# A change to a kernel

A Trainium2 kernel in raw Bass. Each change is traced through the code before it is run; then its result is given, and at the end why.

## The inputs

From the reference program:

~~~python
D_MODEL = 1024
BATCH = 1
SEQ = 128
DEPTH = 4
DEC_BATCH = 1
DEC_SEQ = 128
PAST_LEN = 128
GRID_W = 64
N_MIXERS = 3
N_A = (DEPTH + 2) // 3
N_B = (DEPTH + 1) // 3
N_C = DEPTH // 3
NORM_EPS = 1e-6
D_FF = 256 * ((8 * D_MODEL // 3 + 255) // 256)
FFN_CONV = 3
ML_D_IN = 2 * D_MODEL
ML_HEADS = 4
ML_DK = ML_D_IN // (2 * ML_HEADS)
ML_DV = ML_D_IN // ML_HEADS
ML_CONV = 3
ML_CHUNK = 128
HEAD_DIM = 64
SWA_HEADS = D_MODEL // HEAD_DIM
SWA_KV = SWA_HEADS // 4
SWA_WINDOW = 128
Q_BLOCK = 128
ROPE_BASE = 10000.0
NA_HEADS = D_MODEL // HEAD_DIM
NA_KH = 8
NA_KW = 16
NEG_INF = -1e30
kernel_name = 'hybrid_mlstm_swa_natten_diffusion_step'
~~~

The reference program's inputs, by name, type and shape:

~~~text
x_prompt: float32 [1, 128, 1024]
x_sample: float32 [1, 128, 1024]
state_mlstm_C: float32 [1, 2, 2, 4, 256, 512]
state_mlstm_n: float32 [1, 2, 2, 4, 256]
state_mlstm_m: float32 [1, 2, 2, 4]
cache_swa_k: float32 [1, 1, 4, 128, 64]
cache_swa_v: float32 [1, 1, 4, 128, 64]
cache_na_k: float32 [1, 1, 16, 128, 64]
cache_na_v: float32 [1, 1, 16, 128, 64]
c: float32 [1, 1024]
c_ctx: float32 [1024]
ada_w: float32 [4, 1024, 6144]
ada_b: float32 [4, 6144]
norm_w: float32 [4, 2, 1024]
final_norm_w: float32 [1024]
ffn_w_up: float32 [4, 1024, 5632]
ffn_conv_w: float32 [4, 3, 5632]
ffn_conv_b: float32 [4, 5632]
ffn_w_down: float32 [4, 2816, 1024]
ml_w_up: float32 [2, 1024, 4096]
ml_conv_w: float32 [2, 3, 2048]
ml_conv_b: float32 [2, 2048]
ml_w_qk: float32 [2, 2048, 2048]
ml_w_v: float32 [2, 2048, 2048]
ml_w_gate: float32 [2, 2048, 16]
ml_b_gate: float32 [2, 16]
ml_norm_w: float32 [2, 2048]
ml_skip: float32 [2, 2048]
ml_w_down: float32 [2, 2048, 1024]
swa_w_qkv: float32 [1, 1024, 1536]
swa_sink: float32 [1, 16]
swa_w_o: float32 [1, 1024, 1024]
na_w_qkv: float32 [1, 1024, 3072]
na_rpb: float32 [1, 16, 15, 31]
na_w_o: float32 [1, 1024, 1024]
~~~

## The kernel

This version passes the check below. Parts that the changes do not touch are left out, as marked.

~~~python
import math
import numpy as np
import concourse.bass as bass
import concourse.mybir as mybir
F32 = mybir.dt.float32
F32R = mybir.dt.float32r
ALU = mybir.AluOpType
ACT = mybir.ActivationFunctionType
AX_X = mybir.AxisListType.X
P = 128
D = 1024
DEPTH = 4
T = 128
NS = 2
TOK = NS * T
KD = D // P
# ... lines 17 to 19 left out
DIN = 2 * D
KI = DIN // P
# ... lines 22 to 25 left out
NH = D // HD
# ... lines 27 to 41 left out
_SMALL = [("ident", 128), ("mask_f", 128), ("mask_b", 128), ("na_mask", 128), ("ones", 1), ("cos", 64),
          ("sin", 64), ("ffn_conv_w", DEPTH * 3 * FB), ("ffn_conv_b", DEPTH * FB), ("norm_w", DEPTH * 2 * KD),
          ("ml_conv_w", 2 * 3 * KI), ("ml_conv_b", 2 * KI), ("ml_norm_w", 2 * KI), ("ml_skip", 2 * KI),
          ("n0", 2 * 16), ("m0", 2), ("b_gate", 2), ("sink", NH), ("final_w", KD), ("cond", 2 * KD), ("ada_c", 2 * KD)]
COL = {}
_at = 0
for _name, _n in _SMALL:
# ... lines 49 to 60 stand in the diff
WIDE = [r for r in range(2 * DEPTH) if r % 2 or MIXER[r // 2] == "mlstm"]
def stream_order():
    order = []
    adas = iter([("ada", i, g) for i in range(DEPTH) for g in range(ADA_TILES)
                 if (i, g // ADA_PHASE) != (COLUMN_LAYER, 1)])
    def fill(count):
        order.extend(next(adas) for _ in range(count))
# ... lines 68 to 130 left out
def chunked(w, k0, nk, c0, nc):
    return w[k0 * P:(k0 + nk) * P, c0:c0 + nc].reshape(nk, P, nc).transpose(1, 0, 2).reshape(P, nk * nc)
def unit(u, nk):
    if nk == KD and u < 4 * nk:
        half, rest = divmod(u, 2 * nk)
# ... lines 136 to 144 stand in the diff
        pair, k, rest = unit(u, w.shape[0] // P)
        o = 2 * pair + rest
        out.append(w[k * P:(k + 1) * P, o * P:(o + 1) * P])
    return np.concatenate(out, 1)
def host_tile(tile, w):
# ... lines 150 to 246 left out
def build(nc, io):
    base = (nc.sbuf_base + 63) // 64 * 64
    KB = 1024
    def sb(name, cols, dt, at, rows=P):
# ... lines 251 to 255 left out
    H = sb("H", 2 * KD * TOK, F32R, 72 * KB)
    rA, rB, rX, rT, rW = 88 * KB, 120 * KB, 152 * KB, 168 * KB, 184 * KB
    A = sb("A", 2 * KI * TOK, F32R, rA)
    A_hi, A_lo = A[:, 0:KI * TOK], A[:, KI * TOK:2 * KI * TOK]
    A_both = A[:, :].rearrange("p (e k t) -> p k e t", e=2, t=TOK)
    B = sb("B", 2 * KI * TOK, F32R, rB)
    B_hi, B_lo = B[:, 0:KI * TOK], B[:, KI * TOK:2 * KI * TOK]
    B_both = B[:, :].rearrange("p (e k t) -> p k e t", e=2, t=TOK)
    XCS = sb("XCS", KI * TOK, F32, rX)
# ... lines 265 to 277 left out
    xa = sb("xa", KD * TOK, F32, rT)
    hf = [sb(f"hf{b}", 2 * TOK, F32, rT + 8 * KB + 2 * KB * b) for b in range(2)]
# ... lines 280 to 294 left out
    wide = [sb(f"wide{b}", 2 * T, F32, rW + 4 * KB + KB * b) for b in range(2)]
# ... lines 296 to 313 left out
    bias = sb("bias", NH * T, F32, rX + 8 * KB)
    yrow = sb("yrow", NS * D, F32, rA + 8 * KB)
    at = 192 * KB
# ... lines 317 to 325 left out
    coef_b = small_sb("coef_b", KD * NS)
    coef_g = [small_sb(f"coef_g{v}", KD * NS) for v in range(2)]
# ... lines 328 to 353 left out
    ACC, UP, ADA_PS, MISC = ps[0:4], ps[4:6], ps[6], ps[7]
# ... lines 355 to 360 left out
    def v3(ap, b):
        return ap.rearrange("p (a b) -> p a b", b=b)
    def halves(u):
        return UPS[u % 3][:, :].rearrange("p (b e t) -> p b e t", e=2, t=TOK)
    def beside(t, g, e):
        return t[:, g * 1024:(g + 1) * 1024].rearrange("p (k e t) -> p k e t", e=2, t=TOK)[:, :, e]
# ... lines 367 to 373 stand in the diff
        rows_kept bc_even bc_odd arg_done e_done em_done qs_done p_done den_mm den_done qs2_done qs_hi_done qs_lo_done pt_done var_done
        root_done hn_done ht_mm hc_done kw_done cn_mm cn_evac n_mm n_evac c_landed n_landed m_done m_landed
        z_silu z_mul z_hi z_lo
        up_hi up_sum tg_done cg_half cg_done tv_done cv_half cv_done sg_done gt_done ghi_done glo_done
        cache_landed bias_landed row_a row_d row_k row_v roped tq_mm tq_a tq_d tk_mm tk_a tk_d kv_landed
        s_mm nm_done exp_done esink_in esink_done rsum_done pn_done pt_mm pt_a pt_d o_mm o_hi o_lo
        xa_done yt_mm yrow_a yrow_d y_landed""".split()
    S = {n: nc.alloc_semaphore(n) for n in names}
# ... lines 382 to 385 left out
    def split_hi(act, n, halves=(0, 1)):
# ... lines 387 to 390 left out
        for h in halves:
            m = 2 * n + h
            if m >= SPL:
                act.wait_ge(S["half_used"], m - SPL + 1)
            act.activation(spl_hi[m % SPL][:, :], raw[r % RAW][:, h * HALF:(h + 1) * HALF],
                           ACT.Copy).then_inc(S["hi_done"], 1)
    def split_lo(dve, n, halves=(0, 1)):
# ... lines 398 to 400 left out
        for h in halves:
            m = 2 * n + h
            dve.wait_ge(S["hi_done"], m + 1)
            dve.tensor_tensor(spl_lo[m % SPL][:, :], raw[r % RAW][:, h * HALF:(h + 1) * HALF],
                              spl_hi[m % SPL][:, :].bitcast(F32), ALU.subtract).then_inc(S["lo_done"], 1)
    def tile_used(eng, n):
        eng.wait_ge(S["half_used"], 2 * n + 2)
    def pair_used(eng, n0, nk, pair):
        eng.wait_ge(S["half_used"], 2 * n0 + -(-pair_end(pair, nk) // 8))
    def ends_pair(nk, t):
        return [p for p in range(4) if -(-pair_end(p, nk) // 16) == t + 1]
    def o_column(k):
        g = k // 2
        return 512 * (2 * (g % 2) + g // 2) + TOK * (k % 2)
# ... lines 415 to 420 stand in the diff
    def y_columns(s, g):
        return yrow[:, s * D + g * TOK:s * D + (g + 1) * TOK]
    class Link:
        def __init__(self, eng, name):
            self.eng, self.sem, self.n = eng, S[name], 0
        def __call__(self, ins):
            ins.then_inc(self.sem, 1)
# ... lines 428 to 430 left out
    with nc.Block() as block:
        @block.sync
        def _(sp):
# ... lines 434 to 455 left out
            sp.dma_start(io["y_prompt"][0, :, 0:512], yrow[:, 0:512]).then_inc(S["y_landed"], 16)
            sp.wait_ge(S["yrow_d"], 2)
            sp.dma_start(io["y_prompt"][0, :, 512:D], yrow[:, 512:D]).then_inc(S["y_landed"], 16)
            sp.wait_ge(S["yrow_d"], 4)
# ... lines 460 to 472 stand in the diff
                            x_hi, x_lo = chunk(k0 + 4 * h + k)
                            out = bank[:, b * TOK:(b + 1) * TOK]
                            st = first and h == 0 and b == 0 and k == 0
                            en = last and h == 1 and b == 1 and k == 3
                            pe.matmul(out, w_hi, x_hi, start=st, stop=False, skip_group_check=True)
                            pe.matmul(out, w_hi, x_lo, start=False, stop=False, skip_group_check=True)
                            mm = pe.matmul(out, w_lo, x_hi, start=False, stop=en, skip_group_check=True)
                    mm.then_inc(S["half_used"], 1)
            def queries_keys(n, k0, banks):
                for h in range(2):
                    m = 2 * n + h
                    pe.wait_ge(S["lo_done"], m + 1)
                    for k in range(4):
                        kk = k0 + 4 * h + k
                        blocks = [slice(k * 256 + b * P, k * 256 + b * P + P) for b in range(2)]
                        for b, c in enumerate(blocks):
                            pe.matmul(v3(banks[b][:, :], TOK), spl_hi[m % SPL][:, c], B_both[:, kk], start=kk == 0, stop=False,
                                      skip_group_check=True)
                        for b, c in enumerate(blocks):
                            mm = pe.matmul(banks[b][:, 0:TOK], spl_lo[m % SPL][:, c], B_both[:, kk, 0], start=False,
                                           stop=kk == KI - 1, skip_group_check=True)
                    mm.then_inc(S["half_used"], 1)
            def wide_up(n, banks, norm=None):
                for h in range(2):
                    m = 2 * n + h
# ... lines 498 to 505 stand in the diff
                                      start=kk == 0, stop=False, skip_group_check=True)
                        for b, c in enumerate(blocks):
                            mm = pe.matmul(banks[:, b * 512:b * 512 + TOK], spl_lo[m % SPL][:, c],
                                           H[:, kk * 512:kk * 512 + TOK], start=False, stop=kk == KD - 1,
                                           skip_group_check=True)
                    mm.then_inc(S["half_used"], 1)
            def rows_stationary(n, chunk, first, last, free=None):
                for h in range(2):
                    m = 2 * n + h
                    pe.wait_ge(S["lo_done"], m + 1)
                    for s in range(NS):
                        if first and h == 0:
                            free(s)
                        a_hi, a_lo = chunk(h, s)
                        for a, parts in ((a_hi, (spl_hi, spl_lo)), (a_lo, (spl_hi,))):
                            for w in parts:
                                for c in range(2):
                                    st = first and h == 0 and a is a_hi and w is spl_hi
                                    en = last and h == 1 and a is a_lo
# ... lines 525 to 538 stand in the diff
                                mm = pe.matmul(banks[s][:, :], a, w[m % SPL][:, k * 512:(k + 1) * 512],
                                               start=t == h == k == 0 and a is a_hi and w is spl_hi,
                                               stop=t == h == k == 1 and a is a_lo, skip_group_check=True)
                    mm.then_inc(S["half_used"], 1)
            def project_wide(n0, t, nk, r, rows, chunk, ready):
                for h in range(2):
# ... lines 545 to 547 left out
                    for c in range(0, 8, 2):
                        pair, k, _ = unit(16 * t + 8 * h + c, nk)
                        blocks = [slice((c + o) * P, (c + o + 1) * P) for o in range(2)]
                        x_hi, x_lo = chunk(k)
                        st, en = k == 0, k == nk - 1
                        if pair < 3:
                            for o, b in enumerate(blocks):
                                bank = ps[2 * pair + o]
                                pe.matmul(v3(bank[:, :], TOK) if nk == KI else bank[:, :], spl_hi[m % SPL][:, b], rows(k),
                                          start=st, stop=False, skip_group_check=True)
                            for o, b in enumerate(blocks):
# ... lines 559 to 572 stand in the diff
                    m = 2 * (n0 + t) + h
                    pe.wait_ge(S["lo_done"], m + 1)
                    if ready is not None:
                        ready(2 * t + h)
                    for c in range(8):
                        pair, k, o = unit(16 * t + 8 * h + c, nk)
                        w_hi, w_lo = (w[m % SPL][:, c * P:(c + 1) * P] for w in (spl_hi, spl_lo))
                        x_hi, x_lo = chunk(k)
                        out = ACC[pair][:, o * TOK:(o + 1) * TOK]
                        st, en = k == 0 and o == 0, k == nk - 1 and o == 1
                        pe.matmul(out, w_hi, x_hi, start=st, stop=False, skip_group_check=True)
                        pe.matmul(out, w_hi, x_lo, start=False, stop=False, skip_group_check=True)
                        mm = pe.matmul(out, w_lo, x_hi, start=False, stop=en, skip_group_check=True)
                    mm.then_inc(S["half_used"], 1)
            def ada(i, g):
                phase, k = divmod(g, ADA_PHASE)
                r = POS["ada", i, g]
                if k == 0 and i + phase:
                    pe.wait_ge(S["modT_done"], mod_index(i, phase))
                landed(pe, r)
                for j in range(4):
                    mm = pe.matmul(ADA_PS[32 * j:32 * j + ADA_M, 0:ADA_N], cond_wide[:, k * ADA_M:(k + 1) * ADA_M],
                                   raw[r % RAW][:, j * ADA_N:(j + 1) * ADA_N], start=k == 0, stop=k == ADA_PHASE - 1,
                                   skip_group_check=True)
                mm.then_inc(S["ada_used"], 1)
            adas = iter(ADAS)
            def fill(count):
                for _ in range(count):
                    _, i, g = next(adas)
                    ada(i, g)
# ... lines 603 to 614 left out
            def square_sums(q):
                pe.wait_ge(S["sqa_done"], 3 * (q + 1))
                for s in range(NS):
                    pe.matmul(MISC[:, s:s + 1], sqa[:, s * T:(s + 1) * T], sc("ones"), start=s == 0, stop=False,
                              skip_group_check=True)
                for c in range(2):
                    pe.wait_ge(S["sq_done"], 5 * q + 4 + c)
                    for s in range(NS):
                        mm = pe.matmul(MISC[:, s:s + 1], sq[1][:, c * TOK + s * T:c * TOK + (s + 1) * T], sc("ones"),
                                       start=False, stop=c == 1, skip_group_check=True)
                mm.then_inc(S["ssq_mm"], 1)
            def roots(q):
                pe.wait_ge(S["rstd_done"], q + 1)
                for s in range(NS):
                    mm = pe.matmul(MISC[:, TOK + s * T:TOK + (s + 1) * T], rstd[:, s:s + 1].to_broadcast([P, P]), ident,
# ... lines 630 to 636 stand in the diff
                    normalisers()
                if late:
                    state(1, MH - 1, range(2))
                if q:
                    fill(before)
# ... lines 642 to 649 left out
            def mlstm(i):
# ... lines 651 to 659 left out
                for k in range(KI):
                    w_hi, w_lo = wg_hi[:, 16 * k:16 * k + 16], wg_lo[:, 16 * k:16 * k + 16]
# ... lines 662 to 672 left out
                for b in range(2):
                    for hs in range(4 * b, 4 * b + 4):
# ... lines 675 to 677 left out
                        for c in range(2):
                            mm = pe.matmul(ACC[b][:, (hs % 4) * T:(hs % 4 + 1) * T], col(K, 2 * h + c, s),
                                           col(Q, 2 * h + c, s), start=hs % 4 == 0 and c == 0, stop=c == 1,
                                           skip_group_check=True)
# ... lines 682 to 731 left out
            def denominators(j, h):
# ... lines 733 to 737 left out
                pe.matmul(UP[0][:, :], sc("ones").to_broadcast([P, P]), Pw[h % 2][:, :], start=True, stop=False,
                          skip_group_check=True)
# ... lines 740 to 746 left out
            def values(i, j, h):
# ... lines 748 to 754 left out
                for d in range(2):
# ... lines 756 to 762 left out
                    mm.then_inc(S["half_used"], 1)
# ... lines 764 to 789 left out
            def attention(i):
                a = i - 1
                nb = 4 if a == 0 else 8
                A, B = (ACC[0], ACC[1]), (UP[1], MISC)
# ... lines 794 to 844 left out
                def values(u):
# ... lines 846 to 852 left out
                    for pair in range(2):
                        for src in range(1 + s):
                            for e in range(2):
# ... lines 856 to 861 left out
                                mm = pe.matmul(UP[0][HD * e:HD * e + HD, pair * T:(pair + 1) * T], vals, PTa[s][:, o:o + T],
                                               start=pair == 0 and src == 0, stop=src == s, skip_group_check=True)
                    mm.then_inc(S["o_mm"], 1)
                def output_half(h):
                    pe.wait_ge(S["o_lo"], 8 * a + 4)
# ... lines 867 to 873 stand in the diff
                    pe.wait_ge(S["cache_landed"], 16)
                    keys(0)
                    pe.wait_ge(S["row_k"], 2)
                    pe.wait_ge(S["row_v"], 2)
                    half_rows(("q", i, 1, 0), A)
# ... lines 879 to 916 left out
                    output_half(1)
                    weights(7)
                    values(6)
                    fill(2)
                    values(7)
# ... lines 922 to 928 stand in the diff
                    half_rows(("qkv", i, 2, 0, 0), A)
                    pe.wait_ge(S["row_a"], 4)
                    pe.wait_ge(S["row_d"], 4)
                    pe.wait_ge(S["cache_landed"], 32)
                    pe.wait_ge(S["tq_a"], 3)
# ... lines 934 to 1039 left out
            for g in range(4):
                if g == 3:
                    square_sums(2 * DEPTH)
                if g < 2:
                    pe.wait_ge(S["x_done"], 5 * (2 * DEPTH - 1) + 3)
# ... lines 1045 to 1052 left out
        def _(act):
            def copy(out, in_, sem, scale=1.0):
                act.activation(out, in_, ACT.Copy, scale=scale).then_inc(S[sem], 1)
            def square(q, pair):
                if pair % 2 == 0 and 3 * q + pair > 0:
                    act.wait_ge(S["sqa_done"], 3 * q + pair - 1)
                elif pair == 1 and q:
                    act.wait_ge(S["ssq_mm"], q)
                elif pair == 3:
                    act.wait_ge(S["sqa_done"], 3 * q + 1)
                parts = 2 if pair == 3 else 1
                for c in range(parts):
                    if q == 0:
                        act.wait_ge(S["x_loaded"], 16)
                    else:
                        act.wait_ge(S["x_done"], 5 * (q - 1) + pair + c + 1)
                    o = slice(c * 512 // parts, (c + 1) * 512 // parts)
                    act.activation(sq[pair % 2][:, o], x[:, pair * 512 + o.start:pair * 512 + o.stop], ACT.Square
                                   ).then_inc(S["sq_done"], 1)
            def norm(q):
                late = q == 2 * DEPTH - 1
                if q in (1, 2 * DEPTH - 1):
                    normalisers(q // (2 * DEPTH - 1))
# ... lines 1076 to 1083 stand in the diff
                for t in range(begin, count):
                    split_hi(act, n0 + t + 1)
                    for pair in ends_pair(nk, t - 1):
                        square(q, pair)
                square(q, 3)
            def splits(n0, count):
# ... lines 1090 to 1093 left out
            def mlstm(i):
# ... lines 1095 to 1121 left out
                for g in range(4):
                    split_hi(act, n0 + 2 * g + 1)
                    if g == 0:
                        act.wait_ge(S["gates_mm"], j + 1)
                        act.activation(g16[0:16, :], MISC[0:16, 0:TOK], ACT.Identity,
                                       bias=sc("b_gate", j, rows=16)).then_inc(S["g16_done"], 1)
# ... lines 1128 to 1132 left out
                    if g == 1:
# ... lines 1134 to 1136 left out
                        act.activation(gA[0:36, :], gA[0:36, :], ACT.Ln, bias=1.0).then_inc(S["row_act"], 1)
                    if g == 3:
                        act.wait_ge(S["row_dve"], ROW_DVE * j + ROW_G)
                        act.activation(RBW[0:36, :], RB[0:36, T:TOK], ACT.Exp,
                                       bias=sc("m0", j, rows=36)).then_inc(S["row_act"], 1)
# ... lines 1142 to 1178 left out
                def z_silu(t):
                    tile_used(act, INDEX["ml_z", i, t])
                    act.wait_ge(S["z_mul"], 8 * j + t + 1)
                    act.activation(t1[t % 2][:, :], UP[t % 2][:, :], ACT.Silu).then_inc(S["z_silu"], 1)
# ... lines 1183 to 1234 left out
            def exps(j, h):
                q = 4 * j + h
                act.wait_ge(S["arg_done"], 2 * q + 2)
                for d in range(2):
                    for s in range(NS):
                        o = (2 * d + s) * T
                        act.activation(E[h % 2][:, o:o + T], E[h % 2][:, o:o + T], ACT.Exp,
                                       bias=ccol[:, 36 * s + 32 * d + h:36 * s + 32 * d + h + 1]
# ... lines 1243 to 1256 left out
            def state(j, h, parts=range(4)):
# ... lines 1258 to 1260 left out
                for e in parts:
                    act.wait_ge(S["cn_mm"], 4 * q + e + 1)
                    copy(c_stage[:, e * DV:(e + 1) * DV], ACC[2 + e % 2][:, :], "cn_evac")
                    if e == 3:
                        act.wait_ge(S["cn_evac"], 4 * q + 4)
                        for d in range(2):
                            act.dma_start(io["new_C"][0, j, d, h].rearrange("(c p) v -> p c v", p=P),
                                          v3(c_stage[:, d * HALF:(d + 1) * HALF], DV)).then_inc(S["c_landed"], 16)
# ... lines 1269 to 1277 left out
            def attention(i):
# ... lines 1279 to 1356 left out
                else:
                    act.dma_start(bias[:, :], io["rpb"]).then_inc(S["bias_landed"], 16)
# ... lines 1359 to 1459 left out
            act.activation(cond[:, :], sc("cond", 0, 2 * KD), ACT.Silu).then_inc(S["cond_silu"], 1)
# ... lines 1461 to 1486 left out
            act.wait_ge(S["rstd_done"], 2 * DEPTH + 1)
# ... lines 1488 to 1494 left out
            for name, count in (("y_landed", 4), ("c_landed", 16), ("n_landed", 8), ("m_landed", 4), ("kv_landed", 4)):
                act.wait_ge(S[name], 16 * count)
        @block.vector
        def _(dve):
            link = Link(dve, "dve_link")
            row = Link(dve, "row_dve")
            def copy_mod(i, phase):
                dve.wait_ge(S["ada_used"], INDEX["ada", i, ADA_PHASE * (phase + 1) - 1] + 1)
                dve.wait_ge(S["adab_landed"], 16 * (i + 1))
                dve.tensor_tensor(mod_b[:, :], ADA_PS[:, :], ada_b[:, phase * ADA_N:(phase + 1) * ADA_N],
                                  ALU.add).then_inc(S["modb_done"], 1)
            def mod_columns(i, phase):
# ... lines 1507 to 1509 left out
                for n, coef in enumerate(coef_g if phase == 1 else (coef_b, coef_a)):
                    view = ADA_PS[:, :].rearrange("p (b n j r) -> p n j b r", b=4, n=2, j=2)[:, n, :, :, 0:NS]
                    ins = dve.tensor_copy(coef[:, :].rearrange("p (j b s) -> p j b s", j=2, b=4), view)
                ins.then_inc(S["modT_done"], 1)
# ... lines 1514 to 1518 left out
            def scaled(pair, last):
                o = slice(pair * 512, (pair + 1) * 512)
                co = slice(4 * pair, 4 * pair + 4)
                link.wait()
                ins = dve.tensor_tensor(v3(xa[:, o], T), v3(x[:, o], T), coef_a[:, co].unsqueeze(2).to_broadcast([P, 4, T]),
                                        ALU.mult)
                if last:
# ... lines 1526 to 1532 stand in the diff
                        for c in range(4):
                            k, s = divmod(4 * pair + c, NS)
                            o = slice(k * TOK + s * T, k * TOK + (s + 1) * T)
                            ins = dve.scalar_tensor_tensor(x[:, o], ps[k][:, e * TOK + s * T:e * TOK + (s + 1) * T],
                                                           coef_g[r % 2][:, NS * k + s:NS * k + s + 1], x[:, o],
                                                           ALU.mult, ALU.add)
                        ins.then_inc(S[("x_half", "x_done")[e]], 1)
                        if e == 0:
                            dve.wait_ge(S["x_half"], 3 * wide + pair + 1)
# ... lines 1542 to 1555 stand in the diff
                dve.tensor_scalar(var[:, :], MISC[:, 0:NS], 1.0, D * EPS, ALU.mult, ALU.add).then_inc(S["xvar_done"], 1)
                dve.wait_ge(S["rbc_mm"], q + 1)
            def normal(out, src, g):
                return dve.tensor_tensor(v3(out, TOK), v3(src[:, g * 512:(g + 1) * 512], TOK),
                                         MISC[:, TOK:2 * TOK].unsqueeze(1).to_broadcast([P, 2, TOK]), ALU.mult)
            def norm(q):
# ... lines 1562 to 1573 stand in the diff
                        ins = dve.tensor_tensor(v3(hf[g % 2][:, :], T), v3(xa[:, g * 512:(g + 1) * 512], T),
                                                coef_a[:, 4 * g:4 * g + 4].unsqueeze(2).to_broadcast([P, 4, T]), ALU.mult)
                    ins.then_inc(S["hm_done"], 1)
                    if q == 0 and g == 1:
                        split_lo(dve, 0)
# ... lines 1579 to 1592 left out
            def project(n0, count, nk, r, begin=0, columns=None, dots_of=None):
                for t in range(begin, count):
                    split_lo(dve, n0 + t + 1)
                    if t == begin and columns is not None:
                        columns()
# ... lines 1598 to 1606 stand in the diff
            def side_taps(dst, bank, blk, before, after, half_sem, half_base, done_sem):
                views = []
                for b in range(2):
                    o = slice(b * TOK, (b + 1) * TOK)
                    views.append((v3(dst[:, o], T), v3(bank[:, o], T)))
                for b, (d, p) in enumerate(views):
                    dve.scalar_tensor_tensor(d[:, :, 1:T], p[:, :, 0:T - 1], small[:, before + blk + b:before + blk + b + 1],
                                             d[:, :, 1:T], ALU.mult, ALU.add).then_inc(S[half_sem], 1)
                dve.wait_ge(S[half_sem], half_base)
                for b, (d, p) in enumerate(views):
                    ins = dve.scalar_tensor_tensor(d[:, :, 0:T - 1], p[:, :, 1:T],
                                                   small[:, after + blk + b:after + blk + b + 1],
                                                   d[:, :, 0:T - 1], ALU.mult, ALU.add)
                ins.then_inc(S[done_sem], 1)
            def part(t, base_):
                return t[:, base_ * 512:(base_ + 1) * 512]
            def mlstm(i):
# ... lines 1624 to 1626 left out
                def xc_lo(t):
                    dve.wait_ge(S["xc_hi"], 8 * j + t + 1)
                    dve.tensor_tensor(part(B_lo, t), ow[t % 2][:, :], part(B_hi, t).bitcast(F32),
                                      ALU.subtract).then_inc(S["xc_lo"], 1)
                for t in range(8):
# ... lines 1632 to 1635 left out
                    dve.tensor_tensor(part(A_lo, t), UP[t % 2][:, :], part(A_hi, t).bitcast(F32),
                                      ALU.subtract).then_inc(S["xm_lo"], 1)
# ... lines 1638 to 1641 left out
                    if t == 1:
                        dve.wait_ge(S["wg_hi_done"], j + 1)
                        dve.tensor_tensor(wg_lo[:, :], wg_raw[:, :], wg_hi[:, :].bitcast(F32),
                                          ALU.subtract).then_inc(S["wg_done"], 1)
                xc_lo(7)
                def with_low(dst, g, done, scale):
                    for b in range(2):
                        o = slice(g * 512 + b * TOK, g * 512 + (b + 1) * TOK)
                        dve.wait_ge(S["qk_evac"], 16 * j + 2 * done + b + 1)
                        dve.scalar_tensor_tensor(dst[:, o], ACC[g % 2 * 2 + b][:, TOK:2 * TOK], scale, dst[:, o], ALU.mult,
                                                 ALU.add).then_inc(S["qk_sum"], 1)
                n0 = INDEX["ml_qk", i, 0, 0]
                for g in range(4):
# ... lines 1655 to 1664 left out
                    if g == 2:
# ... lines 1666 to 1691 left out
                        for r0, last in ((0, TOK + T - 1), (32, TOK)):
                            dve.tensor_scalar(m_out[r0:r0 + MH, :], RB[r0:r0 + MH, last:last + 1], -1.0, None,
                                              ALU.mult).then_inc(S["m_done"], 1)
# ... lines 1695 to 1723 left out
                def z_mul(t):
                    dve.wait_ge(S["hc_done"], 4 * j + t // 2 + 1)
                    dve.wait_ge(S["z_silu"], 2 + 8 * j + t + 1)
                    dve.tensor_tensor(part(XCS, t), part(XCS, t), t1[t % 2][:, :], ALU.mult).then_inc(S["z_mul"], 1)
                def z_lo(t):
                    dve.wait_ge(S["z_hi"], 8 * j + t + 1)
                    dve.tensor_tensor(part(A_lo, t), part(XCS, t), part(A_hi, t).bitcast(F32),
                                      ALU.subtract).then_inc(S["z_lo"], 1)
# ... lines 1732 to 1771 left out
            def arguments(j, h):
                q = 4 * j + h
                dve.wait_ge(S[("bc_even", "bc_odd")[h % 2]], 48 * (q // 2 + 1))
                for d, mask in enumerate(("mask_f", "mask_b")):
                    rows = v3(E[h % 2][:, d * TOK:(d + 1) * TOK], T)
                    dve.tensor_tensor(rows, rows, sc(mask, 0, T).unsqueeze(1).to_broadcast([P, NS, T]),
                                      ALU.add).then_inc(S["arg_done"], 1)
                for d in range(2):
                    ins = dve.tensor_tensor(state_queries(h, d), state_queries(h, 1),
                                            wide[h % 2][:, d * T:(d + 1) * T].unsqueeze(1).to_broadcast([P, 2, T]), ALU.mult)
                ins.then_inc(S["qs_done"], 1)
# ... lines 1783 to 1793 left out
            def scaled_queries(j, h):
                q = 4 * j + h
                dve.wait_ge(S["den_done"], q + 1)
                for d in range(2):
                    ins = dve.tensor_tensor(state_queries(h, d), state_queries(h, d),
                                            den[h % 2][:, d * TOK + T:(d + 1) * TOK].unsqueeze(1).to_broadcast([P, 2, T]),
                                            ALU.mult)
                ins.then_inc(S["qs2_done"], 1)
            def queries(j, h):
                q = 4 * j + h
                dve.wait_ge(S["qs_hi_done"], q + 1)
                dve.tensor_tensor(qs_lo[:, :], Q[:, 2 * h * TOK:(2 * h + 2) * TOK], qs_hi[:, :].bitcast(F32),
                                  ALU.subtract).then_inc(S["qs_lo_done"], 1)
            def head(i, j, h):
# ... lines 1808 to 1813 left out
                for s in range(NS):
                    ins = dve.bn_aggr(mv[:, 2 * s:2 * s + 2], bn[:, 6 * s:6 * s + 6])
                ins.then_inc(S["var_done"], 1)
                dve.wait_ge(S["root_done"], q + 1)
                dve.wait_ge(S["var_done"], q + 1)
                for s in range(NS):
                    dve.tensor_scalar(hn[:, s * DV:(s + 1) * DV], ACC[s][:, :], mv[:, 2 * s:2 * s + 1],
                                      rstd[:, s:s + 1], ALU.subtract, ALU.mult).then_inc(S["hn_done"], 1)
            def head_columns(j, h):
                q = 4 * j + h
                dve.wait_ge(S["ht_mm"], q + 1)
                for f in range(4):
                    k = 4 * h + f
                    o = slice(k * TOK, (k + 1) * TOK)
                    ins = dve.scalar_tensor_tensor(XCS[:, o], ACC[2 + f // 2][:, (f % 2) * TOK:(f % 2 + 1) * TOK],
                                                   sc("ml_norm_w", j * KI + k), XCS[:, o], ALU.mult, ALU.add)
                ins.then_inc(S["hc_done"], 1)
            def rope(t, c0, count):
                if count:
                    dve.wait_ge(S["roped"], count)
# ... lines 1834 to 1845 left out
            def attention(i):
# ... lines 1847 to 1859 left out
                def maxima(u):
# ... lines 1861 to 1878 left out
                    if a == 0:
# ... lines 1880 to 1882 left out
                        dve.tensor_tensor(esink[:, :], nm[:, :], nsink[:, 4 * g:4 * g + 4],
                                          ALU.subtract).then_inc(S["esink_in"], 1)
                    else:
                        dve.tensor_scalar(nm[:, :], mx[:, :], -1.0 if s else -HD ** -0.5, None,
                                          ALU.mult).then_inc(S["nm_done"], 1)
# ... lines 1888 to 1900 left out
                def attended(u):
                    g, s = u // 2, u % 2
                    dve.wait_ge(S["o_hi"], 8 * a + u + 1)
                    dve.tensor_tensor(out_pairs(O_lo, g, s), v3(UP[0][:, 0:TOK], T), out_pairs(O_hi, g, s).bitcast(F32),
                                      ALU.subtract).then_inc(S["o_lo"], 1)
# ... lines 1906 to 2024 left out
            def ffn(i):
                n0 = INDEX["ffn_up", i, 0]
                w0 = COL["ffn_conv_w"] + 3 * i * FB
                def gated_lo(j):
                    dve.wait_ge(S["ghi_done"], NJ * i + j + 1)
                    dve.tensor_tensor(beside(G, j, 1), v3(gt[j % 2][:, :], TOK), beside(G, j, 0).bitcast(F32),
                                      ALU.subtract).then_inc(S["glo_done"], 1)
                def sum_up(u):
# ... lines 2033 to 2035 left out
                    dve.tensor_tensor(t, halves(u)[:, :, 1], t, ALU.add).then_inc(S["up_sum"], 1)
                    split_lo(dve, n0 + u + 2, (1,))
                split_lo(dve, n0 + 1)
                for j in range(NJ):
# ... lines 2040 to 2058 left out
                    dve.tensor_tensor(gt[j % 2][:, :], sg[j % 2][:, :], tv[j % 2][:, :], ALU.mult).then_inc(S["gt_done"], 1)
# ... lines 2060 to 2085 left out
            dve.wait_ge(S["ssq_mm"], 2 * DEPTH + 1)
            dve.tensor_scalar(var[:, :], MISC[:, 0:NS], 1.0, D * EPS, ALU.mult, ALU.add).then_inc(S["xvar_done"], 1)
            dve.wait_ge(S["rstd_done"], 2 * DEPTH + 1)
            for s in range(NS):
                for g in range(2, 4):
                    dve.wait_ge(S["yt_mm"], g + 1)
                    dve.tensor_scalar(y_columns(s, g), ROWS[g][:, s * TOK:(s + 1) * TOK], rstd[:, s:s + 1], None,
                                      ALU.mult).then_inc(S["yrow_d"], 1)
        @block.gpsimd
        def _(pool):
# ... lines 2096 to 2104 left out
            def square_total(q):
                done = 3 * q
                for k in range(3):
                    pool.wait_ge(S["sq_done"], 5 * q + (2, 3, 3)[k])
                    if k:
                        pool.wait_ge(S["sqa_done"], done + k)
                    elif q:
                        pool.wait_ge(S["ssq_mm"], q)
                    out, a, b = ((sqa[:, :], sq[0][:, :], sq[1][:, :]), (sqa[:, :], sqa[:, :], sq[0][:, :]),
                                 (sqa[:, 0:TOK], sqa[:, 0:TOK], sqa[:, TOK:2 * TOK]))[k]
                    pool.tensor_tensor(out, a, b, ALU.add).then_inc(S["sqa_done"], 1)
            def norm(q, shift=True):
# ... lines 2117 to 2124 stand in the diff
            for i in range(DEPTH):
                norm(2 * i)
                if MIXER[i] == "mlstm":
                    j = ML_INDEX[i]
                    for t in range(8):
# ... lines 2130 to 2132 left out
                        pool.tensor_tensor(v3(XCS[:, t * 512:(t + 1) * 512], TOK), v3(ow[t % 2][:, :], TOK),
                                           skip.unsqueeze(2).to_broadcast([P, 2, TOK]),
                                           ALU.mult).then_inc(S["xcs_done"], 1)
                    for h in range(MH):
# ... lines 2137 to 2141 left out
                        pool.tensor_tensor(v3(Pw[h % 2][:, :], TOK), v3(E[h % 2][:, :], TOK),
                                           weights.to_broadcast([P, 2, TOK]), ALU.mult).then_inc(S["p_done"], 1)
# ... lines 2144 to 2147 left out
                        pool.tensor_tensor(PT[:, h * TOK:(h + 1) * TOK], Pw[h % 2][:, 0:TOK], Pw[h % 2][:, TOK:2 * TOK],
                                           ALU.add).then_inc(S["pt_done"], 1)
# ... lines 2150 to 2157 left out
                else:
                    for u in range(8):
# ... lines 2160 to 2162 left out
                        pool.tensor_tensor(ev, ev, rsum[:, :].unsqueeze(2).to_broadcast([P, 4, width]),
                                           ALU.mult).then_inc(S["pn_done"], 1)
# ... lines 2165 to 2183 left out
~~~

## The check

Each version is built for the chip and then run in the instruction-level simulator with its race detector on. The run must end, and the outputs must be finite and agree with the reference within bounds. A version can fail by a data race, a semaphore race, a deadlock, NaN or inf, wrong values, a read of memory that it has not written, or a refusal by the build. The simulator fills memory that was never written with NaN and refuses most reads of bytes that still belong to an earlier tile.

## Change 1, to the kernel above

~~~diff
--- before.py
+++ after.py
@@ -49,12 +49,12 @@
     COL[_name] = _at
     _at += _n
 NSMALL = _at
-NORM_FILL = {0: (0, 0, 2), **{q: (1, 1, 3) for q in range(1, 2 * DEPTH - 1)}, 1: (0, 1, 4)}
+NORM_FILL = {0: (0, 0, 2, 0), **{q: (1, 1, 2, 1) for q in range(1, 2 * DEPTH - 1)}, 1: (0, 1, 3, 1)}
 CONV_FILL = {0: 3, 3: 2}
 V_FILL = 1
 HEAD_FILL = {0: [2, 3, 3, 2], 3: [0, 0, 0, 0]}
 FFN_FILL = {2: 1, 3: 1, 4: 1}
-NO_FILL = (0, 0, 0)
+NO_FILL = (0, 0, 0, 0)
 COLUMN_LAYER = 3
 COLUMN_AT = {0: (1, 3, 5, 6, 8), 1: (1, 3, 5, 6, 8), 2: (1, 3, 5, 6, 8, 9)}
 COLUMN_UNITS = [(i, t) for i, at in COLUMN_AT.items() for t in at]
@@ -136,9 +136,13 @@
         pair, rest = divmod(rest, nk)
         return pair, half * nk // 2 + rest // 2, rest % 2
     pair, rest = divmod(u, 2 * nk)
+    if pair == 3:
+        return pair, rest % nk, rest // nk
     return pair, rest // 2, rest % 2
 def pair_end(pair, nk):
     return 1 + max(u for u in range(8 * nk) if unit(u, nk)[0] == pair)
+def block_end(nk):
+    return 7 * nk
 def units(w, t):
     out = []
     for u in range(16 * t, 16 * t + 16):
@@ -367,7 +371,7 @@
     names = """raw0 raw1 raw2 raw3 hi_done lo_done half_used
         loads x_loaded cond_silu cond_zero cond_done ada_used dot_done column0 column1 condr_landed condr_silu condr_kept conda_landed misc_init
         adab_landed modb_done modT_mm modT_done
-        sq_done sqa_done ssq_mm xvar_done pool_chain rstd_done rbc_mm hm_done hf_done hhi_done h_done x_done x_half dve_link
+        sq_done sqa_done ssq_mm xvar_done pool_chain rstd_done rbc_mm hm_first hm_done hf_done hfirst_hi hhi_done h_first h_done x_done x_half dve_link
         xm_hi xm_lo t1_done conv_half conv_done xc_done xc_hi xc_lo xcs_done
         wg_landed wg_hi_done wg_done gates_mm g16_done rows_landed row_dve row_act c_mm
         qk_evac qk_sum st_mm st_evac v_evac_a v_evac_d
@@ -415,6 +419,12 @@
     def out_pairs(t, g, s):
         o = o_column(2 * g)
         return t[:, o:o + 2 * TOK].rearrange("p (a s t) -> p a s t", s=2, t=T)[:, :, s, :]
+    def first_block(c, e):
+        k, s = divmod(c, NS)
+        o = k * 2 * TOK + e * TOK + s * T
+        return H[:, o:o + T]
+    def chunks(q, g):
+        return 4 * q + g + 1 - q
     def state_queries(h, d=None):
         t = Q[:, 2 * h * TOK:(2 * h + 2) * TOK].rearrange("p (c d t) -> p c d t", c=2, d=2)
         return t if d is None else t[:, :, d, :]
@@ -460,13 +470,22 @@
             sp.dma_start(io["y_sample"][0, :, 512:D], yrow[:, D + 512:2 * D]).then_inc(S["y_landed"], 16)
         @block.tensor
         def _(pe):
+            def chunk_ready(q, k):
+                if q and k == 0:
+                    pe.wait_ge(S["h_first"], q)
+                elif q and k == 1:
+                    pe.wait_ge(S["h_done"], 4 * q + 1)
+                elif k % 2 == 0:
+                    if k == 2:
+                        fill(NORM_FILL.get(q, NO_FILL)[3])
+                    pe.wait_ge(S["h_done"], 4 * q + k // 2 + 1)
             def weights_stationary(n, chunk, k0, bank, first, last, norm=None):
                 for h in range(2):
                     m = 2 * n + h
                     pe.wait_ge(S["lo_done"], m + 1)
                     for k in range(4):
-                        if norm is not None and k % 2 == 0:
-                            pe.wait_ge(S["h_done"], 4 * norm + 2 * h + k // 2 + 1)
+                        if norm is not None:
+                            chunk_ready(norm, 4 * h + k)
                         for b in range(2):
                             c = slice(k * 256 + b * P, k * 256 + b * P + P)
                             w_hi, w_lo = spl_hi[m % SPL][:, c], spl_lo[m % SPL][:, c]
@@ -498,8 +517,8 @@
                     pe.wait_ge(S["lo_done"], m + 1)
                     for k in range(4):
                         kk = 4 * h + k
-                        if norm is not None and k % 2 == 0:
-                            pe.wait_ge(S["h_done"], 4 * norm + 2 * h + k // 2 + 1)
+                        if norm is not None:
+                            chunk_ready(norm, kk)
                         blocks = [slice(k * 256 + b * P, k * 256 + b * P + P) for b in range(2)]
                         for b, c in enumerate(blocks):
                             pe.matmul(banks[:, b * 512:(b + 1) * 512], spl_hi[m % SPL][:, c], H[:, kk * 512:(kk + 1) * 512],
@@ -525,14 +544,14 @@
                                     mm = pe.matmul(ACC[2 * s + c][:, :], a, w[m % SPL][:, c * 512:(c + 1) * 512], start=st,
                                                    stop=en, skip_group_check=True)
                     mm.then_inc(S["half_used"], 1)
-            def half_rows(tile, banks, h_base=None):
+            def half_rows(tile, banks, norm=None):
                 t = tile[-1]
                 for h in range(2):
                     m = 2 * INDEX[tile] + h
                     pe.wait_ge(S["lo_done"], m + 1)
-                    if h_base is not None:
-                        pe.wait_ge(S["h_done"], h_base + 2 * t + h + 1)
                     for k in range(2):
+                        if norm is not None:
+                            chunk_ready(norm, 4 * t + 2 * h + k)
                         for s in range(NS):
                             a_hi, a_lo = both_of(H)(4 * t + 2 * h + k, s)
                             for a, w in ((a_hi, spl_hi), (a_hi, spl_lo), (a_lo, spl_hi)):
@@ -559,14 +578,16 @@
                                 mm = pe.matmul(ps[2 * pair + o][:, 0:TOK], spl_lo[m % SPL][:, b], x_hi, start=False, stop=en,
                                                skip_group_check=True)
                             continue
-                        if k == 0:
-                            pe.wait_ge(S["x_done"], 5 * r + 1)
-                        for o, b in enumerate(blocks):
+                        for b, e in zip(blocks, (c, c + 1)):
+                            _, k, o = unit(16 * t + 8 * h + e, nk)
+                            x_hi, x_lo = chunk(k)
+                            if k == o == 0:
+                                pe.wait_ge(S["x_done"], 5 * r + 1)
                             out = ACC[0][:, o * TOK:(o + 1) * TOK]
                             w_hi, w_lo = spl_hi[m % SPL][:, b], spl_lo[m % SPL][:, b]
-                            pe.matmul(out, w_hi, x_hi, start=st and o == 0, stop=False, skip_group_check=True)
+                            pe.matmul(out, w_hi, x_hi, start=k == o == 0, stop=False, skip_group_check=True)
                             pe.matmul(out, w_hi, x_lo, start=False, stop=False, skip_group_check=True)
-                            mm = pe.matmul(out, w_lo, x_hi, start=False, stop=en and o == 1, skip_group_check=True)
+                            mm = pe.matmul(out, w_lo, x_hi, start=False, stop=k == nk - 1 and o == 1, skip_group_check=True)
                     mm.then_inc(S["half_used"], 1)
             def project(n0, t, nk, chunk, ready=None, halves=(0, 1)):
                 for h in halves:
@@ -630,7 +651,7 @@
                                    start=s == 0, stop=s == 1, skip_group_check=True)
                 mm.then_inc(S["rbc_mm"], 1)
             def norm(q):
-                before, between, after = NORM_FILL.get(q, NO_FILL)
+                before, between, after, _ = NORM_FILL.get(q, NO_FILL)
                 late = q == 2 * DEPTH - 1
                 if q in (1, 2 * DEPTH - 1):
                     pe.wait_ge(S["x_done"], 5 * (q - 1) + 3)
@@ -867,7 +888,7 @@
                     project(o0, 0, KD, attended, halves=(h,))
                 if a == 0:
                     for t in range(2):
-                        half_rows(("kv", i, t), A, 8 * i)
+                        half_rows(("kv", i, t), A, 2 * i)
                     for t in range(2):
                         half_rows(("q", i, 0, t), B)
                     pe.wait_ge(S["roped"], 1)
@@ -922,7 +943,7 @@
                     fill(1)
                 else:
                     for t in range(2):
-                        half_rows(("qkv", i, 0, 0, t), A, 8 * i)
+                        half_rows(("qkv", i, 0, 0, t), A, 2 * i)
                     for t in range(2):
                         half_rows(("qkv", i, 1, 0, t), B)
                     queries(0, (ACC[2], ACC[3]), 3)
@@ -1076,8 +1097,15 @@
                 if late:
                     state(1, MH - 1, range(3))
                 for g in range(4):
-                    act.wait_ge(S["hf_done"], 4 * q + g + 1)
-                    copy(beside(H, g, 0), v3(hf[g % 2][:, :], TOK), "hhi_done")
+                    if q and g == 0:
+                        for c in range(4):
+                            if c % 2 == 0:
+                                act.wait_ge(S["hm_first"], 2 * (q - 1) + c // 2 + 1)
+                            act.activation(first_block(c, 0), hf[0][:, c * T:(c + 1) * T], ACT.Identity,
+                                           bias=coef_b[:, c:c + 1]).then_inc(S["hfirst_hi"], 1)
+                    else:
+                        act.wait_ge(S["hf_done"], chunks(q, g))
+                        copy(beside(H, g, 0), v3(hf[g % 2][:, :], TOK), "hhi_done")
                     if late and g == 1:
                         state(1, MH - 1, range(3, 4))
             def project(n0, count, nk, q, begin=0):
@@ -1526,7 +1554,7 @@
                     ins.then_inc(S["xa_done"], 1)
                 else:
                     link(ins)
-            def residual(r, pair):
+            def residual(r, pair, block=None):
                 wide = WIDE.index(r) if r in WIDE else None
                 if wide is not None and pair < 3:
                     for e in range(2):
@@ -1542,14 +1570,15 @@
                     dve.wait_ge(S["x_done"], 5 * r + pair + 1)
                     return
                 bank = ACC[0] if wide is not None else ACC[pair]
-                for c in range(4):
+                for c in range(4) if block is None else range(2 * block, 2 * block + 2):
                     o = slice(pair * 512 + c * T, pair * 512 + (c + 1) * T)
                     g = 4 * pair + c
                     ins = dve.scalar_tensor_tensor(x[:, o], bank[:, c * T:(c + 1) * T], coef_g[r % 2][:, g:g + 1], x[:, o],
                                                    ALU.mult, ALU.add)
                     if c == 3 or pair == 3 and c == 1:
                         ins.then_inc(S["x_done"], 1)
-                dve.wait_ge(S["x_done"], 5 * r + pair + 1 + pair // 3)
+                if block != 0:
+                    dve.wait_ge(S["x_done"], 5 * r + pair + 1 + pair // 3)
             def inverse_rms(q):
                 link.wait()
                 dve.wait_ge(S["ssq_mm"], q + 1)
@@ -1562,12 +1591,25 @@
                 if q:
                     inverse_rms(q)
                 def h_lo(g):
-                    dve.wait_ge(S["hhi_done"], 4 * q + g + 1)
+                    if q and g == 0:
+                        for k in range(2):
+                            dve.wait_ge(S["hfirst_hi"], 4 * (q - 1) + 2 * k + 2)
+                            for c in range(2 * k, 2 * k + 2):
+                                ins = dve.scalar_tensor_tensor(first_block(c, 1), hf[0][:, c * T:(c + 1) * T], coef_b[:, c:c + 1],
+                                                               first_block(c, 0).bitcast(F32), ALU.add, ALU.subtract)
+                            ins.then_inc(S[("h_first", "h_done")[k]], 1)
+                        return
+                    dve.wait_ge(S["hhi_done"], chunks(q, g))
                     dve.tensor_tensor(beside(H, g, 1), v3(hf[g % 2][:, :], TOK), beside(H, g, 0).bitcast(F32),
                                       ALU.subtract).then_inc(S["h_done"], 1)
                 for g in range(4):
                     if g >= 2:
                         dve.wait_ge(S["h_done"], 4 * q + g - 1)
+                    if q and g == 0:
+                        for k in range(2):
+                            o = slice(k * TOK, (k + 1) * TOK)
+                            dve.tensor_tensor(hf[0][:, o], xa[:, o], MISC[:, TOK:2 * TOK], ALU.mult).then_inc(S["hm_first"], 1)
+                        continue
                     if q:
                         ins = normal(hf[g % 2][:, :], xa, g)
                     else:
@@ -1598,9 +1640,18 @@
                     if (dots_of, t) in COLUMN_UNITS:
                         dot(dots_of, COLUMN_UNITS.index((dots_of, t)))
                     for pair in ends_pair(nk, t):
+                        if pair == 3:
+                            continue
                         pair_used(dve, n0, nk, pair)
                         residual(r, pair)
                         scaled(pair, r == 2 * DEPTH - 1)
+                    if -(-block_end(nk) // 16) == t + 1:
+                        dve.wait_ge(S["half_used"], 2 * n0 + -(-block_end(nk) // 8))
+                        residual(r, 3, 0)
+                    if t + 1 == count:
+                        pair_used(dve, n0, nk, 3)
+                        residual(r, 3, 1)
+                        scaled(3, r == 2 * DEPTH - 1)
             def splits(n0, count):
                 for t in range(count):
                     split_lo(dve, n0 + t + 1)
@@ -2117,8 +2168,8 @@
                 square_total(q)
                 pool.wait_ge(S["xvar_done"], q + 1)
                 pool.tensor_tensor(rstd[:, :], var[:, :], half_pow[:, :], ALU.pow).then_inc(S["rstd_done"], 1)
-                for g in range(4 if shift else 0):
-                    pool.wait_ge(S["hm_done"], 4 * q + g + 1)
+                for g in range(1 if q else 0, 4 if shift else 0):
+                    pool.wait_ge(S["hm_done"], chunks(q, g))
                     t = v3(hf[g % 2][:, :], T)
                     pool.tensor_tensor(t, t, coef_b[:, 4 * g:4 * g + 4].unsqueeze(2).to_broadcast([P, 4, T]),
                                        ALU.add).then_inc(S["hf_done"], 1)
~~~

### Trace

1. Diff in order.
- `NORM_FILL`/`NO_FILL` gain a fourth entry.
- `unit` orders pair 3 block by block; `block_end(nk)=7*nk` is new.
- Semaphores `hm_first`, `hfirst_hi`, `h_first` are added.
- Helpers `first_block` and `chunks` are added.
- PE: `chunk_ready` replaces the `h_done` waits in `weights_stationary`, `wide_up` and `half_rows`, and holds the fourth fill.
- PE: the pair-3 path of `project_wide` follows the new unit order in bank `ACC[0]`.
- ACT: for q>0, group 0 of the norm adds `coef_b` itself and writes H.
- DVE: `residual` can handle half of pair 3; `norm` and `h_lo` split group 0; `project` runs pair 3 in two blocks.
- Pool: the shift skips group 0 for q>0.

2. Do the norm counts still match? `hm_done`, `hf_done` and `hhi_done` now get 4 at q=0 and 3 afterwards. `chunks(1,1)=5` is the first after 4, `chunks(1,3)=7` the last; `chunks(2,1)=8` follows 7; `chunks(7,3)=25` equals 4+21. They agree.

3. The new semaphores. `hm_first` gets 2 per norm with q>0; ACT waits 2(q-1)+1 and +2: at q=1, 1 and 2; at q=7, 13 and 14. `hfirst_hi` gets 4, and DVE waits 4(q-1)+2 and +4: at q=1, 2 and 4. `h_first` gets 1 per norm, and PE waits q. `h_done` still gets 4, the first from k=1 of `h_lo(0)`. Matching.

4. Does PE read H too early? Chunk 0 waits for `h_first` q, chunk 1 for `h_done` 4q+1, chunk 2 for 4q+2, chunk 4 for 4q+3. At q=0 the even chunks keep the old wait. `half_rows(..., 2*i)` gives 4*2i, equal to the old 8i. Each chunk is covered.

5. Addresses and operands of group 0. `first_block(3,1)` has k=1, s=1, so it starts at 512+256+128=896, which is where `beside(H,0,1)` puts k=1, s=1. The hf columns 384:512 and `coef_b[:,3]` are the same block. ACT writes hi=hf+b, and DVE writes (hf+b)-hi by ADD then SUBTRACT, which is legal with one pointer scalar and SBUF inputs.

6. Reuse hazards. Could ACT read `coef_b` before it is written, or DVE overwrite it too soon? ACT waits for `hm_first`, raised by DVE after its earlier column copies; DVE later waits for `hfirst_hi`, so ACT's reads are finished. H from the previous norm is protected because DVE passed `rbc_mm`, which PE raises after its earlier H matmuls; the Trainium skill says matmuls complete in program order. hf[0] is rewritten at g=2 after `h_done` 4q+1. These accesses close.

7. Fill totals. (1,1,3)=5 and (1,1,2,1)=5; (0,1,4)=5 and (0,1,3,1)=5. `chunk_ready` meets k=2 once per pass through a tile or tile pair. The stream builder's body and the calls to `copy_mod` are left out, so whether a moved ada tile meets an earlier DVE wait cannot be settled; no printed line shows a cycle.

8. Pair 3 unit order. For nk=8, units 48..55 are o=0, k=0..7 and 56..63 are o=1. For nk=22, 132..153 are o=0 and 154..175 are o=1. Host `units` uses the same function. In `project_wide` the start is only at k==o==0; o=1 finds its bits cleared in the same bank and overwrites first. Values and flags hold, with the stop at k=nk-1, o=1.

9. Counts in `residual`. Block 0 has c=0,1 and increments at c==1, giving 5r+4; block 1 has c=2,3 and increments at c==3, giving 5r+5. ACT's `square(q,3)` waits for exactly these two. With nk=8 block 0 falls at t=3 with `half_used` 2n0+7, then 2n0+8. With nk=16 it falls at t=6, 2n0+14. With nk=22 it falls at t=9, 2n0+20. `scaled(3)` runs after block 1.

10. What does PE do while DVE runs block 0? `dve.wait_ge(S["half_used"], 2 * n0 + -(-block_end(nk) // 8))` then `residual(r, 3, 0)` reads `bank[:, c * T:(c + 1) * T]` for c=0,1, columns 0:256. The bank is `ACC[0]` on the wide path and `ACC[3]` otherwise: 512 fp32 columns, 2 KiB, one bank. For nk=8, PE has finished units 0..55 and goes on to 56..63, whose output is `out = ACC[0][:, o * TOK:(o + 1) * TOK]` with o=1, columns 256:512 of the same bank, all 128 partitions.

11. Does any wait hold PE back? Its next half needs `lo_done` for its own weights. DVE issued `split_lo(dve, n0 + t + 1)` for the following tile at the top of the same iteration, and this tile's split one iteration before, both ahead of block 0's residual. The `x_done` wait at k==o==0 is for 5r+1, pair 0, before block 0 of pair 3. Nothing between units 55 and 56 waits for x_done 5r+4. With nk=16, units 112..127 likewise run free; with nk=22, units 154..175 do.

12. Would disjoint columns save it? The Trainium skill's PSUM page says that a TensorE write and a VectorE access to one bank and quadrant at the same time raise `PSUM_COLLISION`, even at disjoint columns, and tells authors to guard by bank. Previously DVE read pair 3 only after all of its units, so PE had finished with the bank. The removed line `for pair in ends_pair(nk, t)` covering pair 3 carried that protection. The conflict stands on both the wide and the plain path.

13. Forecast. The semaphore arithmetic, addresses and weight layout hold. The unseen fill placement is only a possible deadlock. The PE write to columns 256:512 beside the DVE read of columns 0:256 of one bank is unordered from the first residual on, so a bank conflict is the likely first failure. The remaining doubt is whether the detector judges by bank or by bytes.

Verdict before the run: it fails with a data race (chance of passing: 32 in 100).

### Result

The version failed with a data race.

~~~text
PsumBankConflict: PSUM bank conflict (core 0): DVE READ(ps0) and the earlier PE WRITE(ps0) both use PSUM bank 0, partitions 0-31, and nothing orders them: the earlier instruction is PE instruction #2237 and engine DVE is only synchronized with PE instructions through #2218.
Prior Instruction I-3423 :  PE Matmult out=[dt.float32@ps0_set+256:[[1024, 128], [1, 256]]] in=[dt.float32r@A_63_set+1536:[[8192, 128], [1, 256]], dt.float32r@spl_hi2_55_set+768:[[1024, 128], [1, 128]]] start_tensor_calc=False stop_tensor_calc=False tile_size=(128, 128) tile_position=(0, 0) 
Current Instruction I-16432 : DVE TensorScalarPtr wait:S[half_used]>=118 out=[dt.float32@x_61_set+1536:[[2048, 128], [1, 128]]] in=[dt.float32@ps0_set:[[1024, 128], [1, 128]], dt.float32@coef_g0_141_set+12:[[16, 128], [1, 1]], dt.float32@x_61_set+1536:[[2048, 128], [1, 128]]] op0=AluOpType.mult reverse0=False op1=AluOpType.add reverse1=False apply_transpose=False is_tensor_scalar_addr=False is_scalar_tensor_tensor=True is_tensor_tensor_scan=False negate_second_output=False 
~~~

## Trying a fix

Steps 10 to 12 found it. PE #2237 writes `ps0_set+256`, block 1 of pair 3, while the DVE read waits only for `half_used` 118, `2 * n0 + 14` with nk=16. Each block needs its own bank, on the plain path too.

~~~diff
--- before.py
+++ after.py
@@ -584,9 +584,9 @@
                             if k == o == 0:
                                 pe.wait_ge(S["x_done"], 5 * r + 1)
-                            out = ACC[0][:, o * TOK:(o + 1) * TOK]
+                            out = ACC[1 - o][:, 0:TOK]
                             w_hi, w_lo = spl_hi[m % SPL][:, b], spl_lo[m % SPL][:, b]
-                            pe.matmul(out, w_hi, x_hi, start=k == o == 0, stop=False, skip_group_check=True)
+                            pe.matmul(out, w_hi, x_hi, start=k == 0, stop=False, skip_group_check=True)
                             pe.matmul(out, w_hi, x_lo, start=False, stop=False, skip_group_check=True)
-                            mm = pe.matmul(out, w_lo, x_hi, start=False, stop=k == nk - 1 and o == 1, skip_group_check=True)
+                            mm = pe.matmul(out, w_lo, x_hi, start=False, stop=k == nk - 1, skip_group_check=True)
                     mm.then_inc(S["half_used"], 1)
             def project(n0, t, nk, chunk, ready=None, halves=(0, 1)):
@@ -600,6 +600,6 @@
                         w_hi, w_lo = (w[m % SPL][:, c * P:(c + 1) * P] for w in (spl_hi, spl_lo))
                         x_hi, x_lo = chunk(k)
-                        out = ACC[pair][:, o * TOK:(o + 1) * TOK]
-                        st, en = k == 0 and o == 0, k == nk - 1 and o == 1
+                        out = ACC[pair][:, o * TOK:(o + 1) * TOK] if pair < 3 else (ACC[3], UP[0])[o][:, 0:TOK]
+                        st, en = k == 0 and (o == 0 or pair == 3), k == nk - 1 and (o == 1 or pair == 3)
                         pe.matmul(out, w_hi, x_hi, start=st, stop=False, skip_group_check=True)
                         pe.matmul(out, w_hi, x_lo, start=False, stop=False, skip_group_check=True)
@@ -655,5 +655,5 @@
                 late = q == 2 * DEPTH - 1
                 if q in (1, 2 * DEPTH - 1):
-                    pe.wait_ge(S["x_done"], 5 * (q - 1) + 3)
+                    pe.wait_ge(S["x_done"], 5 * (q - 1) + 4)
                     normalisers()
                 if late:
@@ -1063,5 +1063,5 @@
                     square_sums(2 * DEPTH)
                 if g < 2:
-                    pe.wait_ge(S["x_done"], 5 * (2 * DEPTH - 1) + 3)
+                    pe.wait_ge(S["x_done"], 5 * (2 * DEPTH - 1) + 4)
                 pe.wait_ge(S["xa_done"], g + 1)
                 for s in range(NS):
@@ -1570,9 +1570,10 @@
                     dve.wait_ge(S["x_done"], 5 * r + pair + 1)
                     return
-                bank = ACC[0] if wide is not None else ACC[pair]
+                last = (ACC[1], ACC[0]) if wide is not None else (ACC[3], UP[0])
                 for c in range(4) if block is None else range(2 * block, 2 * block + 2):
                     o = slice(pair * 512 + c * T, pair * 512 + (c + 1) * T)
                     g = 4 * pair + c
-                    ins = dve.scalar_tensor_tensor(x[:, o], bank[:, c * T:(c + 1) * T], coef_g[r % 2][:, g:g + 1], x[:, o],
+                    bank, b = (ACC[pair], c) if pair < 3 else (last[c // 2], c % 2)
+                    ins = dve.scalar_tensor_tensor(x[:, o], bank[:, b * T:(b + 1) * T], coef_g[r % 2][:, g:g + 1], x[:, o],
                                                    ALU.mult, ALU.add)
                     if c == 3 or pair == 3 and c == 1:
~~~

PE fills the second block in another bank while DVE reads the first. On the wide path `x_done` 5r+1 frees both banks. On the plain path `UP[0]` is likely free once all attended chunks are ready. Each block starts its own group. Left-out uses of `ACC[1]` or `UP[0]`, and the moved fills from step 7, remain the risks. Chance of passing: 76 in 100.

The patched version passed the check.

The run confirms that separate banks close the conflict on both paths in the simulator; the patched version was not run on a chip. It cures the fault and keeps the early first block. The two waits raised to +4 were a precaution against left-out uses of `ACC[1]`. With them PE holds the normalisers and the last rows until block 0's residual. That `UP[0]` is free also rests on left-out lines.

## Why change 1 failed

The rule is the Trainium skill's, on its PSUM page: a TensorE write beside a VectorE read in one bank and quadrant collides, even at disjoint columns. Before the change, `pair_used` on pair 3's full end held the residual back until PE had finished both blocks. A chip would be harmed when the two overlap: the page measured error 1004 and mostly wrong data for colliding reads.

The trace in hindsight. The forecast was right. Steps 10 to 12 decided it.

- Step 10 is false where, for nk=8, it gives the output of units 56..63 as `out = ACC[0][:, o * TOK:(o + 1) * TOK]`. The printed nk=8 case is the attention output, which goes through `project` and writes `ACC[pair]`, so `ACC[3]`. Its two blocks still share one bank.
- Step 11 is loose in "with nk=22, units 154..175 do". The wait at 2n0+20 already covers units through 159, so 160..175 are unordered against the read.
- Step 12 is false in "The removed line `for pair in ends_pair(nk, t)`". The line stays with `if pair == 3: continue`; what went for block 0 is the wait on pair 3's full end.

The result settles step 13's doubt: the detector judges by bank. The plain path's conflict was not reported by a run of its own. Steps 6 and 7 rest partly on left-out lines; step 7's possible deadlock did not appear in the patched version.

To carry over. When a change lets one engine drain part of an accumulator earlier, find the bank of the part still being written. If it is the same bank and quadrant, disjoint columns do not help: a wait must order the drain and the writes there, on one side or the other, or the parts need separate banks.
